# A change to a kernel

A Trainium2 kernel in raw Bass. Each change is traced through the code before it is run; then its result is given, and at the end why.

## The inputs

From the reference program:

~~~python
D_MODEL = 1024
BATCH = 1
SEQ = 128
DEPTH = 1
DEC_BATCH = 1
DEC_SEQ = 256
PAST_LEN = 128
GRID_W = 64
D_SSM = 512
SSM_GROUP = 16
N_SSM_GROUPS = D_SSM // SSM_GROUP
SSM_STATE = 64
N_DIR = 2
D_GMLP = D_MODEL - D_SSM
GMLP_HEADS = 4
GMLP_HEAD_DIM = D_GMLP // GMLP_HEADS
CHUNK = 128
D_MIX = D_SSM + D_GMLP
D_IN = D_SSM + 2 * D_GMLP
N_EXPERTS = 16
N_EXPERT_GROUPS = 4
EXPERTS_PER_GROUP = N_EXPERTS // N_EXPERT_GROUPS
TOP_K = 2
D_EXPERT = 512
N_MOD = 6
EPS = 1e-6
DT_MIN = 1e-3
DT_MAX = 1e-1
kernel_name = "hybrid_s5_gmlp_grouped_moe_diffusion_step"
~~~

The reference program's inputs, by name, type and shape:

~~~text
x_prompt: float32 [1, 128, 1024]
x_sample: float32 [1, 256, 1024]
c: float32 [1, 1024]
state_ssm_re: float32 [1, 1, 2, 32, 64]
state_ssm_im: float32 [1, 1, 2, 32, 64]
c_ctx: float32 [1024]
norm1_w: float32 [1, 1024]
norm2_w: float32 [1, 1024]
w_mod: float32 [1, 1024, 6144]
b_mod: float32 [1, 6144]
w_in: float32 [1, 1024, 1536]
ssm_a_re: float32 [1, 2, 32, 64]
ssm_a_im: float32 [1, 2, 32, 64]
ssm_log_dt: float32 [1, 2, 32]
ssm_b_re: float32 [1, 2, 32, 64, 16]
ssm_b_im: float32 [1, 2, 32, 64, 16]
ssm_c_re: float32 [1, 2, 32, 16, 64]
ssm_c_im: float32 [1, 2, 32, 16, 64]
ssm_d: float32 [1, 512]
w_glu: float32 [1, 512, 512]
gmlp_ln_w: float32 [1, 512]
gmlp_ln_b: float32 [1, 512]
gmlp_w_s: float32 [1, 4, 128, 128]
gmlp_b_s: float32 [1, 4, 128]
w_out: float32 [1, 1024, 1024]
router_w: float32 [1024, 16]
router_b: float32 [16]
w_gate: float32 [1, 16, 1024, 512]
w_up: float32 [1, 16, 1024, 512]
w_down: float32 [1, 16, 512, 1024]
final_norm_w: float32 [1024]
~~~

## The kernel

This version passes the check below. Parts that the changes do not touch are left out, as marked.

~~~python
from contextlib import ExitStack
import concourse.bass as bass
from concourse import mybir
F32 = mybir.dt.float32
I32 = mybir.dt.int32
U32 = mybir.dt.uint32
ALU = mybir.AluOpType
ACT = mybir.ActivationFunctionType
AX = mybir.AxisListType
P = 128
D = 1024
KD = D // P
DS = 512
NT = 3
CH = 4
NC = 97
TOK = NC * CH
T0 = [0, 132, 260]
GP = 16
Q = 2 * GP
ROWS = 98
LAT = 33
HEADS = 4
NE = 16
DE = 512
PAIRS = 2 * NT * P
SORTED = PAIRS + P
UNIT = 4096
EPS = 1e-6
PI = 3.141592653589793
BIG = 1.0e30
class Steps:
    def __init__(self, eng, sem):
        self.eng, self.sem, self.n = eng, sem, 0
    def __call__(self, ins):
        ins.then_inc(self.sem, 1)
        self.n += 1
        return self.n
    def settle(self, n=None):
        self.eng.wait_ge(self.sem, self.n if n is None else n)
def build(nc, io):
    ctx = ExitStack()
    with ctx:
        sems = {}
        def S(name):
            if name not in sems:
                sems[name] = ctx.enter_context(nc.semaphore(name))
            return sems[name]
        arena = ctx.enter_context(nc.sbuf_tensor("arena", [P, 9 * UNIT + 16128], F32))
        n_i = ctx.enter_context(nc.sbuf_tensor("n_i", [P, NE], I32))
        off_i = ctx.enter_context(nc.sbuf_tensor("off_i", [P, NE], I32))
        pos_u = ctx.enter_context(nc.sbuf_tensor("pos_u", [P, 8], U32))
        wts = ctx.enter_context(nc.sbuf_tensor("wts", [P, 8], F32))
        psum = ctx.enter_context(nc.psum_tensor("psum", [P, 8, 512], F32))
        bank = [psum[:, i, :] for i in range(8)]
        def view(off, *dims):
            n = 1
            for x in dims:
                n *= x
            v = arena[:, off:off + n]
            if len(dims) == 2:
                v = v.rearrange("p (a b) -> p a b", a=dims[0])
            if len(dims) == 3:
                v = v.rearrange("p (a b c) -> p a b c", a=dims[0], b=dims[1])
            if len(dims) == 4:
                v = v.rearrange("p (a b c d) -> p a b c d", a=dims[0], b=dims[1], c=dims[2])
            return v
        def slot(s):
            return s * UNIT
        F = 9 * UNIT
        X = view(F, NT, D)
        h1T = view(F + 3072, KD, TOK)
        yT = h1T
        U = view(F + 6176, GP, NC)
        L = view(F + 7728, GP, P)
# ... lines 76 to 80 left out
        BT = view(slot(7), 2, Q, 16)
        Bb = view(slot(7) + 1024, 2, Q, 16)
        Cbd = view(slot(8) + 2048, 2, Q, 32)
        CA = view(slot(3), 2, Q, P)
        BB = [view(slot(5), Q, P), view(slot(2), Q, P)]
        rawB = arena[0:64, slot(6):slot(6) + 2048]
        rawC = arena[0:64, F + 7728:F + 7728 + 2048]
        CT = view(F + 9776, 2, Q, 16)
# ... lines 89 to 91 left out
        V = view(slot(5), 2 * ROWS, 32)
# ... lines 93 to 101 left out
        mrow1 = arena[0:2, slot(8):slot(8) + 2048]
        n2rows = view(F + 13872, D)
        mrow = arena[0:2, slot(2) + 1024:slot(2) + 4096]
        g2rows = view(F + 10240, 2, D)
        h2 = view(slot(6), NT, D)
        h2T = view(F + 3072, KD, NT * P)
        hsr = view(slot(7), 6, D)
        hTs = view(F + 3072, KD, SORTED)
        ystage = view(F + 12288, D)
        actT = view(F + 13312, 4, P)
        sg = view(F + 13824, 2, P)
        picked = view(slot(3), NT, 2, D)
        fnw = view(slot(5), D)
        cur = [F + 14928]
        def small(*dims):
            n = 1
            for x in dims:
                n *= x
            v = view(cur[0], *dims)
            cur[0] += n
            assert cur[0] <= F + 16128
            return v
        ident = small(P)
# ... lines 125 to 137 left out
        def temp(*dims):
            n = 1
            for x in dims:
                n *= x
            v = view(pc[0], *dims)
            pc[0] += n
            assert pc[0] <= slot(7)
            return v
# ... lines 146 to 159 left out
        hsd = nc.dram_tensor("sorted_tokens", (SORTED, D), F32, kind="Internal").ap()
        modd = nc.dram_tensor("modulation_rows", (6, 2, D), F32, kind="Internal").ap()
        ysd = nc.dram_tensor("sorted_outputs", (SORTED, D), F32, kind="Internal").ap()
# ... lines 163 to 165 left out
        wg = io["w_gate"][0].rearrange("e (k p) n -> p e k n", p=P)
        wu = io["w_up"][0].rearrange("e (k p) n -> p e k n", p=P)
        wd = io["w_down"][0].rearrange("e (k p) n -> p e k n", p=P)
        def mod_half(m, h):
            return ("mod", 2 * m + h, w_mod[:, :, m * D + h * 512:m * D + h * 512 + 512])
        def in_part(n):
            return ("in", n, w_in[:, :, n * 512:n * 512 + 512])
        units = [mod_half(0, 0), mod_half(0, 1), mod_half(1, 0), mod_half(1, 1), in_part(0), in_part(1), in_part(2)] \
            + [mod_half(m, h) for m in (2, 4, 3, 5) for h in range(2)]
        RING = 2
        NPRE = 13
        GROUPS = 3
        EROUNDS = NE // GROUPS
        def chunk_dst(t, b):
            return U[32 * t:32 * t + 32, b:GP:4, :]
        def chunk_src(t, b):
            return psum[32 * b:32 * b + 32, 0:4, 0:TOK].rearrange("p c (j t) -> p t c j", t=CH)[:, t, :, :]
        def eunits(g):
            return view(slot(3 * g), KD, 512), view(slot(3 * g + 1), KD, 512), view(slot(3 * g + 2), 4, D)
        router_w = view(slot(6) + 3840, KD, NE)
        rbrow = view(slot(6) + 3968, NE)
        rc = [slot(6) + 3072]
        def rtemp(*dims):
            n = 1
            for x in dims:
                n *= x
            v = view(rc[0], *dims)
            rc[0] += n
            assert rc[0] <= slot(6) + 3840
            return v
# ... lines 196 to 201 left out
        desc_i = rtemp(NE).bitcast(I32)
        sgm = view(slot(6), 4, TOK)
        xtmp = view(F + 6176 + 2048, 512)
        FAM = "abc"
        block = ctx.enter_context(nc.Block())
        @block.sync
        def _(sp):
            def prologue_unit(i):
                if i >= RING:
                    sp.wait_ge(S("unit_used"), i - RING + 1)
                sp.dma_start(view(slot(i % RING), KD, 512), units[i][2]).then_inc(S(f"unit_in{i % RING}"), 16)
            sp.wait_ge(S("vec_in"), 5 * 16)
            prologue_unit(0)
# ... lines 215 to 236 left out
                sp.dma_start(wout[h], w_out[:, :, h * 512:h * 512 + 512]).then_inc(S("wout_in"), 16)
            for i in range(9, 15):
                prologue_unit(i)
            def load(g, e):
                for name, dst, w in zip(("gate", "up", "down"), eunits(g), (wg, wu, wd)):
                    if not isinstance(e, int) or e >= GROUPS:
                        for f in FAM:
                            if name == "gate":
                                sp.wait_ge(S(f"act_done_{f}"), (e - (GROUPS - 1)) * 4)
                            if name == "down":
                                sp.wait_ge(S(f"evac_v_{f}"), (e - (GROUPS - 1)) + 1)
                    src = w[:, e, :, :] if isinstance(e, int) else \
                        w[:, bass.ds(e, 1), :, :].rearrange("p o k n -> p (o k) n")
                    sp.dma_start(dst, src).then_inc(S(f"{name}_in{g}"), 16)
            sp.wait_ge(S("y_ready"), 4)
            sp.wait_ge(S("modd_in2"), 16)
            sp.dma_start(g1rows.rearrange("p a b -> p (a b)"),
                         modd[2].rearrange("s d -> (s d)").partition_broadcast(P)).then_inc(S("g1_in"), 16)
            sp.wait_ge(S("states_copied"), 1)
            load(1, 1)
            sp.wait_ge(S("yt_done"), 4)
            sp.dma_start(n2rows, io["norm2_w"][0].partition_broadcast(P)).then_inc(S("n2_in"), 16)
            for i, m in enumerate((4, 3)):
                sp.wait_ge(S(f"modd_in{m}"), 16)
                sp.dma_start(abrows[:, i].rearrange("p a b -> p (a b)"),
                             modd[m].rearrange("s d -> (s d)").partition_broadcast(P)).then_inc(S("ab_in"), 16)
            sp.wait_ge(S("unit_used"), 15)
            sp.wait_ge(S("modd_in5"), 16)
            load(0, 0)
            for t in range(6):
                if t == 0:
                    sp.wait_ge(S("tok_sent"), 16 * 7)
                sp.dma_start(hsr[:, t, :], hsd[t * P:(t + 1) * P, :]).then_inc(S(f"hs_in{t}"), 16)
            sp.wait_ge(S("hs_ready"), 12)
            sp.dma_start(g2rows.rearrange("p a b -> p (a b)"),
                         modd[5].rearrange("s d -> (s d)").partition_broadcast(P)).then_inc(S("g2_in"), 16)
            sp.wait_ge(S("routed"), 1)
            load(2, 2)
            with sp.Fori(1, EROUNDS) as r:
                for g in range(GROUPS):
                    load(g, r * GROUPS + g)
            load(0, NE - 1)
            for f in FAM:
                sp.wait_ge(S(f"evac_v_{f}"), NE - 2 + 1)
            sp.dma_start(fnw, io["final_norm_w"].partition_broadcast(P)).then_inc(S("fnw_in"), 16)
            sp.wait_ge(S("states_copied"), 1)
            for ri, name in enumerate(("out_re", "out_im")):
                dst = io[name].rearrange("a b d (g t) n -> (a b d g) (t n)", t=2)
                sp.dma_start(dst, statesT[32 * ri:32 * ri + 32, :]).then_inc(S("out_done"), 16)
            for t in range(NT):
                sp.wait_ge(S("final_done"), t + 1)
                dst = io["out_p"][0] if t == 0 else io["out_s"][0, (t - 1) * P:t * P, :]
                sp.dma_start(dst, X[:, t, :]).then_inc(S("out_done"), 16)
            sp.wait_ge(S("out_done"), 16 * 5)
        @block.tensor
        def _(pe):
# ... lines 293 to 295 left out
            pe.wait_ge(S("d_in"), 4 * 16)
            tr(bank[7][:, 0:96], vrows[0:96, :], ident[0:96, 0:96]).then_inc(S("vec_ready"), 1)
            pe.wait_ge(S("a_in"), 4 * 16)
            tr(bank[6][:, 0:P], arow[:, :], ident[:, :])
            pe.wait_ge(S("adt_done"), 1)
            tr(bank[6][:, P:P + 64], adrow[0:64, :], ident[0:64, 0:64]).then_inc(S("acol_ready"), 1)
            def unit_wait(i):
                pe.wait_ge(S(f"unit_in{i % RING}"), 16 * (i // RING + 1))
                return view(slot(i % RING), KD, 512)
            def modulation(i, b, bias):
                w = unit_wait(i)
                out = bank[b][0:2, :]
                for k in range(KD):
                    last = mm(out, sil[:, k, :], w[:, k, :], start=(k == 0), stop=(k == KD - 1 and not bias))
                if bias:
                    last.then_inc(S("unit_used"), 1)
                    for kk in range(4):
                        c = 32 + 4 * units[i][1] + kk
                        last = mm(out[:, kk * P:(kk + 1) * P], vecT[:, c:c + 1].broadcast_to([P, 2]), ident[:, :],
                                  start=False, stop=(kk == 3))
                return last
# ... lines 317 to 347 left out
            def z_columns(w, c, out):
                for k in range(KD):
                    last = mm(out, w[:, k, c * P:(c + 1) * P], h1T[:, k, :], start=(k == 0), stop=(k == KD - 1))
                return last
# ... lines 352 to 484 left out
            for n in range(12):
                t, h = divmod(n, 2)
                pe.wait_ge(S(f"hs_in{t}"), 16)
                if n >= 4:
                    pe.wait_ge(S("hs_copied_a") if n % 2 == 0 else S("hs_copied_v"), (n - 4) // 2 + 1)
                for kk in range(4):
                    k = 4 * h + kk
                    last = tr(bank[n % 4][:, kk * P:(kk + 1) * P], hsr[:, t, k * P:(k + 1) * P], ident[:, :])
                last.then_inc(S("hs_ready"), 1)
            pe.wait_ge(S("hs_copied_a"), 6)
            pe.wait_ge(S("hs_copied_v"), 6)
            pe.wait_ge(S("pad_done"), 1)
            pe.wait_ge(S("int_done"), 1)
            def one_pass(f, e, g, width, start):
                wgt, wup, wdn = eunits(g)
                for j in range(4):
                    for c, w in ((0, wgt), (P, wup)):
                        for k in range(KD):
                            last = mm(bank[j][:, c:c + width], w[:, k, j * P:(j + 1) * P],
                                      hTs[:, k, bass.ds(start, width)], start=(k == 0), stop=(k == KD - 1))
                    last.then_inc(S(f"gu_ready_{f}"), 1)
            def down(f, e, g, width):
                wdn = eunits(g)[2]
                for h in range(2):
                    for j in range(4):
                        last = mm(bank[4 + h][0:width, :], actT[:, j, 0:width], wdn[:, j, h * 512:h * 512 + 512],
                                  start=(j == 0), stop=(j == 3))
                    last.then_inc(S(f"down_ready_{f}"), 1)
            def expert(e, g, round_):
                n = pe.value_load(n_i[0:1, bass.ds(e, 1)], min_val=0, max_val=NT * P)
                start = pe.value_load(off_i[0:1, bass.ds(e, 1)], min_val=0, max_val=PAIRS)
                pe.wait_ge(S(f"gate_in{g}"), 16 * (round_ + 1))
                pe.wait_ge(S(f"up_in{g}"), 16 * (round_ + 1))
                with pe.If(n > 64):
                    one_pass("a", e, g, P, start)
                with pe.Else():
                    one_pass("a", e, g, 64, start)
                pe.wait_ge(S(f"down_in{g}"), 16 * (round_ + 1))
                pe.wait_ge(S("act_done_a"), (e + 1) * 4)
                for x in FAM:
                    pe.wait_ge(S(f"evac_a_{x}"), e + 1)
                    pe.wait_ge(S(f"evac_v_{x}"), e + 1)
                with pe.If(n > 64):
                    down("a", e, g, P)
                with pe.Else():
                    down("a", e, g, 64)
                for i, (f, before) in enumerate((("b", "a"), ("c", "b"))):
                    with pe.If(n > P * (i + 1)):
                        first = pe.value_load(off_i[0:1, bass.ds(e, 1)], min_val=0, max_val=PAIRS - P * (i + 1))
                        one_pass(f, e, g, P, first + P * (i + 1))
                        pe.wait_ge(S(f"act_done_{f}"), (e + 1) * 4)
                        pe.wait_ge(S(f"evac_a_{before}"), e + 2)
                        pe.wait_ge(S(f"evac_v_{before}"), e + 2)
                        down(f, e, g, P)
                    with pe.Else():
                        pe.sem_inc(S(f"gu_ready_{f}"), 4)
                        pe.sem_inc(S(f"down_ready_{f}"), 2)
            with pe.Fori(0, EROUNDS) as r:
                for g in range(GROUPS):
                    expert(r * GROUPS + g, g, r)
            expert(NE - 1, 0, EROUNDS)
        @block.scalar
        def _(act):
            A = nc.scalar.activation
            a = Steps(act, S("act_own"))
            for r0, src in ((0, io["c_ctx"].rearrange("(k p) -> k p", p=P)),
# ... lines 551 to 553 left out
                            (32, io["b_mod"][0].rearrange("(k p) -> k p", p=P))):
                act.dma_start(vrows[r0:r0 + src.shape[0], :], src).then_inc(S("vec_in"), 16)
            for t in range(NT):
                src = io["x_prompt"][0] if t == 0 else io["x_sample"][0, (t - 1) * P:t * P, :]
                act.dma_start(X[:, t, :], src).then_inc(S("x_in"), 16)
            act.wait_ge(S("dt_in"), 32)
            A(dtr[0:64, 0:2], dtr[0:64, 0:2], ACT.Exp).then_inc(S("dt_ready"), 1)
# ... lines 561 to 566 left out
            def first_rows(i):
                act.wait_ge(S("unit_used"), i + 1)
                A(mrow1[:, i * 512:(i + 1) * 512], bank[(4, 7)[i % 2]][0:2, :], ACT.Copy).then_inc(S("mrow_done"), 1)
# ... lines 570 to 613 left out
            def ln_root():
                act.wait_ge(S("ln_var"), 1)
                A(st[:, 16:19], st[:, 12:15], ACT.Sqrt, bias=epsc[:, 0:1]).then_inc(S("ln_root"), 1)
# ... lines 617 to 644 left out
            for n in range(6):
                act.wait_ge(S("h2t_ready"), n + 1)
                t, h = divmod(n, 2)
                A(h2T[:, 4 * h:4 * h + 4, t * P:(t + 1) * P], bank[n % 4][:, :].rearrange("p (a b) -> p a b", a=4),
                  ACT.Copy).then_inc(S("h2t_copied"), 1)
            act.wait_ge(S("logits_ready"), 1)
            A(r1.rearrange("p a b -> p (a b)"), bank[4][:, 0:NT * NE], ACT.Exp, scale=-1.0).then_inc(S("exp_done"), 1)
            for n in range(0, 12, 2):
                act.wait_ge(S("hs_ready"), n + 1)
                t, h = divmod(n, 2)
                A(hTs[:, 4 * h:4 * h + 4, t * P:(t + 1) * P], bank[n % 4][:, :].rearrange("p (a b) -> p a b", a=4),
                  ACT.Copy).then_inc(S("hs_copied_a"), 1)
            act.wait_ge(S("int_done"), 1)
            act.wait_ge(S("tok_sent"), 16 * 7)
            for f in FAM:
                act.sem_inc(S(f"evac_a_{f}"), 1)
                act.sem_inc(S(f"written_{f}"), 16)
            def one_pass(f, e, i, start):
                for j in range(4):
                    act.wait_ge(S(f"gu_ready_{f}"), e * 4 + j + 1)
                    if j >= 2:
                        act.wait_ge(S(f"act_done_{f}"), e * 4 + j - 1)
                    A(sg[:, j % 2, :], bank[j][:, 0:P], ACT.Silu).then_inc(S(f"silu_done_{f}"), 1)
                act.wait_ge(S(f"down_ready_{f}"), e * 2 + 1)
                if f == "a":
                    for x in FAM:
                        act.wait_ge(S(f"written_{x}"), (e + 1) * 16)
                else:
                    act.wait_ge(S("written_a" if f == "b" else "written_b"), (e + 2) * 16)
                A(ystage[:, 0:512], bank[4][:, :], ACT.Copy).then_inc(S(f"evac_a_{f}"), 1)
                act.wait_ge(S(f"evac_a_{f}"), e + 2)
                act.wait_ge(S(f"evac_v_{f}"), e + 2)
                act.dma_start(ysd[bass.ds(start + P * i, P), :], ystage[:, :]).then_inc(S(f"written_{f}"), 16)
            def expert(e):
                start = act.value_load(off_i[0:1, bass.ds(e, 1)], min_val=0, max_val=PAIRS)
                one_pass("a", e, 0, start)
                for i, f in enumerate("bc", 1):
                    n = act.value_load(n_i[0:1, bass.ds(e, 1)], min_val=0, max_val=NT * P)
                    with act.If(n > P * i):
                        start = act.value_load(off_i[0:1, bass.ds(e, 1)], min_val=0, max_val=PAIRS - P * i)
                        one_pass(f, e, i, start)
                    with act.Else():
                        act.sem_inc(S(f"silu_done_{f}"), 4)
                        act.sem_inc(S(f"evac_a_{f}"), 1)
                        act.sem_inc(S(f"written_{f}"), 16)
            with act.Fori(0, NE) as e:
                expert(e)
            for t in range(NT):
                act.wait_ge(S("x2_done"), t + 1)
                a(A(picked[:, t, 0, :], X[:, t, :], ACT.Square, accum_out=st[:, t:t + 1]))
# ... lines 695 to 698 left out
        def _(dve):
            V_ = nc.vector
            d = Steps(dve, S("dve_own"))
            def v(ins):
                d(ins)
                d.settle()
# ... lines 705 to 735 left out
            def cmul(o, x, y):
                d(tt(tp[0][:, :], x[:, 0, :], y[:, 0, :], ALU.mult))
                d(tt(tp[1][:, :], x[:, 1, :], y[:, 1, :], ALU.mult))
                d(tt(tp[2][:, :], x[:, 0, :], y[:, 1, :], ALU.mult))
                v(tt(tp[3][:, :], x[:, 1, :], y[:, 0, :], ALU.mult))
                d(tt(o[:, 0, :], tp[0][:, :], tp[1][:, :], ALU.subtract))
                v(tt(o[:, 1, :], tp[2][:, :], tp[3][:, :], ALU.add))
# ... lines 743 to 768 left out
            def over_h(x, n=16):
                return x.unsqueeze(2).broadcast_to([P, Q, n])
            def halves(o, in0, in1, op):
                for g in range(2):
                    part = slice(64 * g, 64 * g + 64)
                    d(tt(o[part, :, 16 * g:16 * g + 16], in0[part], in1[part], op))
# ... lines 775 to 846 left out
            def row_pair(f, b):
                return V[:, f:b + 1:b - f, :].rearrange("p d (i g) -> p d i g", i=2)
# ... lines 849 to 923 left out
            def first_max(o, x, n, prio, scratch):
                v(V_.tensor_reduce(q1[:, 0:NT], x, AX.X, ALU.max))
                v(tt(scratch, x, q1[:, 0:NT].unsqueeze(2).broadcast_to([P, NT, n]), ALU.is_equal))
                v(tt(scratch, scratch, prio, ALU.mult))
                v(V_.tensor_reduce(q1[:, 0:NT], scratch, AX.X, ALU.max))
                v(tt(o, scratch, q1[:, 0:NT].unsqueeze(2).broadcast_to([P, NT, n]), ALU.is_equal))
# ... lines 930 to 957 left out
                v(V_.tensor_reduce(q1[:, 0:NT], o, AX.X, ALU.add))
                v(cp(pos_u[:, c:c + 3], q1[:, 0:NT]))
            dve.sem_inc(S("routed"), 1)
            for n in range(1, 12, 2):
                dve.wait_ge(S("hs_ready"), n + 1)
                t, h = divmod(n, 2)
                cp(hTs[:, 4 * h:4 * h + 4, t * P:(t + 1) * P],
                   bank[n % 4][:, :].rearrange("p (a b) -> p a b", a=4)).then_inc(S("hs_copied_v"), 1)
            for f in FAM:
                dve.sem_inc(S(f"evac_v_{f}"), 1)
            def one_pass(f, e):
                for j in range(4):
                    dve.wait_ge(S(f"silu_done_{f}"), e * 4 + j + 1)
                    tt(actT[:, j, :], sg[:, j % 2, :], bank[j][:, P:2 * P], ALU.mult).then_inc(S(f"act_done_{f}"), 1)
                dve.wait_ge(S(f"down_ready_{f}"), e * 2 + 2)
                if f == "a":
                    for x in FAM:
                        dve.wait_ge(S(f"written_{x}"), (e + 1) * 16)
                else:
                    dve.wait_ge(S("written_a" if f == "b" else "written_b"), (e + 2) * 16)
                cp(ystage[:, 512:D], bank[5][:, :]).then_inc(S(f"evac_v_{f}"), 1)
            def expert(e):
                one_pass("a", e)
                for i, f in enumerate("bc"):
                    n = dve.value_load(n_i[0:1, bass.ds(e, 1)], min_val=0, max_val=NT * P)
                    with dve.If(n > P * (i + 1)):
                        one_pass(f, e)
                    with dve.Else():
                        dve.sem_inc(S(f"act_done_{f}"), 4)
                        dve.sem_inc(S(f"evac_v_{f}"), 1)
            with dve.Fori(0, NE) as e:
                expert(e)
            dve.wait_ge(S("g2_in"), 16)
            for t in range(NT):
                dve.wait_ge(S(f"picked_in{t}"), 32)
# ... lines 993 to 1004 left out
        def _(pool):
            G = nc.gpsimd
            p = Steps(pool, S("pool_own"))
            def w(ins):
                p(ins)
                p.settle()
# ... lines 1011 to 1051 left out
            G.tensor_copy(desc[:, :], desc_i).then_inc(S("tri_done"), 1)
            pool.wait_ge(S("rw_in"), 32)
            pool.wait_ge(S("n2_in"), 16)
            pool.wait_ge(S("ab_in"), 32)
            w(G.tensor_scalar(abrows[:, 0], abrows[:, 0], 1.0, None, ALU.add))
            G.tensor_tensor(abrows[:, 0], abrows[:, 0], n2rows[:, :].unsqueeze(1).broadcast_to([P, 2, D]),
                            ALU.mult).then_inc(S("a2_done"), 1)
            pool.wait_ge(S("routed"), 1)
            for k in range(2):
                for t in range(NT):
                    pool.indirect_dma_start(
                        out=hsd, out_offset=bass.IndirectOffsetOnAxis(ap=pos_u[:, 3 * k + t:3 * k + t + 1], axis=0),
                        in_=h2[:, t, :], in_offset=None).then_inc(S("tok_sent"), 16)
            pool.dma_start(ysd[PAIRS:SORTED, :], h2[:, 0, :]).then_inc(S("tok_sent"), 16)
            G.memset(hTs[:, :, PAIRS:SORTED], 0.0).then_inc(S("pad_done"), 1)
            for f in FAM:
                pool.wait_ge(S(f"written_{f}"), 16 * (NE + 1))
            for t in range(NT):
                for k in range(2):
                    pool.indirect_dma_start(
# ... lines 1072 to 1074 left out
IN_NAMES = ["x_prompt", "x_sample", "c", "state_ssm_re", "state_ssm_im", "c_ctx", "norm1_w", "norm2_w", "w_mod",
# ... lines 1076 to 1078 left out
OUTS = [("out_p", (1, 128, 1024)), ("out_s", (1, 256, 1024)), ("out_re", (1, 1, 2, 32, 64)),
        ("out_im", (1, 1, 2, 32, 64))]
def kernel(**inputs):
# ... lines 1082 to 1086 left out
    for name in IN_NAMES:
        a = np.ascontiguousarray(inputs[name])
        arrays[f"in_{name}"] = a
        io[name] = nc.dram_tensor(f"in_{name}", a.shape, mybir.dt.from_np(a.dtype), kind="ExternalInput").ap()
    for name, shape in OUTS:
        io[name] = nc.dram_tensor(name, shape, F32, kind="ExternalOutput").ap()
# ... lines 1093 to 1096 left out
~~~

## The check

Each version is built for the chip and then run in the instruction-level simulator with its race detector on. The run must end, and the outputs must be finite and agree with the reference within bounds. A version can fail by a data race, a semaphore race, a deadlock, NaN or inf, wrong values, a read of memory that it has not written, or a refusal by the build. The simulator fills memory that was never written with NaN and refuses most reads of bytes that still belong to an earlier tile. The race detector takes semaphore waits and drains, with what follows from them, as order. Queue order serves between TensorE's matmuls and transposes, except in the row-tile case below; on another engine it does not order a compute instruction's write after an earlier compute instruction's read, whatever the distance. It also counts as data races, when nothing orders them, two engines on one PSUM bank and 32-partition quadrant, reads included; two matmuls from different row tiles of one tiling mode into one bank and quadrant; and two Pool instructions in which different Q7 cores both read or both write the same 16 partitions, the cores being counted from each operand's start partition. A wait on an engine's compute instruction covers its earlier compute instructions. Most reads of SBUF or PSUM bytes last written under another tensor's name are refused, padding included.

## Change 1, to the kernel above

~~~diff
--- before.py
+++ after.py
@@ -2,6 +2,7 @@
 import concourse.bass as bass
 from concourse import mybir
 F32 = mybir.dt.float32
+F32R = mybir.dt.float32r
 I32 = mybir.dt.int32
 U32 = mybir.dt.uint32
 ALU = mybir.AluOpType
@@ -47,6 +48,7 @@
                 sems[name] = ctx.enter_context(nc.semaphore(name))
             return sems[name]
         arena = ctx.enter_context(nc.sbuf_tensor("arena", [P, 9 * UNIT + 16128], F32))
+        arena_base = nc.sbuf_base - (9 * UNIT + 16128) * 4
         n_i = ctx.enter_context(nc.sbuf_tensor("n_i", [P, NE], I32))
         off_i = ctx.enter_context(nc.sbuf_tensor("off_i", [P, NE], I32))
         pos_u = ctx.enter_context(nc.sbuf_tensor("pos_u", [P, 8], U32))
@@ -102,16 +104,30 @@
         mrow1 = arena[0:2, slot(8):slot(8) + 2048]
         n2rows = view(F + 13872, D)
         mrow = arena[0:2, slot(2) + 1024:slot(2) + 4096]
-        g2rows = view(F + 10240, 2, D)
+        g2rows = view(slot(0), 2, D)
         h2 = view(slot(6), NT, D)
         h2T = view(F + 3072, KD, NT * P)
         hsr = view(slot(7), 6, D)
-        hTs = view(F + 3072, KD, SORTED)
-        ystage = view(F + 12288, D)
-        actT = view(F + 13312, 4, P)
-        sg = view(F + 13824, 2, P)
+        sg = view(F + 13312, DE)
+        hidden = view(F + 13824, DE)
+        ystage = view(F + 13824, D)
         picked = view(slot(3), NT, 2, D)
-        fnw = view(slot(5), D)
+        fnw = view(slot(1), D)
+        def split_pair(name, off, *dims):
+            n = 1
+            for x in dims:
+                n *= x
+            return [nc.alloc_sbuf_tensor_at(f"{name}_{part}", [P, *dims], F32R, offset=arena_base + 4 * (off + i * n))
+                    for i, part in enumerate(("hi", "lo"))]
+        def overlay(name, off, *dims):
+            return nc.alloc_sbuf_tensor_at(name, [P, *dims], F32, offset=arena_base + 4 * off)
+        raw = {"gate": overlay("gate_raw", slot(0), KD, DE), "up": overlay("up_raw", slot(1), KD, DE),
+               "down": overlay("down_raw", slot(2), 4, D)}
+        hTs = overlay("sorted_rows", F + 3072, KD, SORTED)
+        wsplit = {"gate": split_pair("gate", slot(3), KD, DE), "up": split_pair("up", slot(5), KD, DE),
+                  "down": split_pair("down", slot(7), 4, D)}
+        xs = split_pair("x", F + 10240, KD, P)
+        hs = split_pair("hidden", F + 12288, 4, P)
         cur = [F + 14928]
         def small(*dims):
             n = 1
@@ -174,14 +190,10 @@
             + [mod_half(m, h) for m in (2, 4, 3, 5) for h in range(2)]
         RING = 2
         NPRE = 13
-        GROUPS = 3
-        EROUNDS = NE // GROUPS
         def chunk_dst(t, b):
             return U[32 * t:32 * t + 32, b:GP:4, :]
         def chunk_src(t, b):
             return psum[32 * b:32 * b + 32, 0:4, 0:TOK].rearrange("p c (j t) -> p t c j", t=CH)[:, t, :, :]
-        def eunits(g):
-            return view(slot(3 * g), KD, 512), view(slot(3 * g + 1), KD, 512), view(slot(3 * g + 2), 4, D)
         router_w = view(slot(6) + 3840, KD, NE)
         rbrow = view(slot(6) + 3968, NE)
         rc = [slot(6) + 3072]
@@ -202,7 +214,12 @@
         desc_i = rtemp(NE).bitcast(I32)
         sgm = view(slot(6), 4, TOK)
         xtmp = view(F + 6176 + 2048, 512)
-        FAM = "abc"
+        def fam(p):
+            return "first" if p == 0 else "more"
+        def nth(p, e):
+            return e if p == 0 else e * 2 + p - 1
+        def before(p, e):
+            return ([("first", e + 1), ("more", e * 2 + 1)], [("first", e + 2)], [("more", e * 2 + 2)])[p]
         block = ctx.enter_context(nc.Block())
         @block.sync
         def _(sp):
@@ -237,23 +254,17 @@
                 sp.dma_start(wout[h], w_out[:, :, h * 512:h * 512 + 512]).then_inc(S("wout_in"), 16)
             for i in range(9, 15):
                 prologue_unit(i)
-            def load(g, e):
-                for name, dst, w in zip(("gate", "up", "down"), eunits(g), (wg, wu, wd)):
-                    if not isinstance(e, int) or e >= GROUPS:
-                        for f in FAM:
-                            if name == "gate":
-                                sp.wait_ge(S(f"act_done_{f}"), (e - (GROUPS - 1)) * 4)
-                            if name == "down":
-                                sp.wait_ge(S(f"evac_v_{f}"), (e - (GROUPS - 1)) + 1)
-                    src = w[:, e, :, :] if isinstance(e, int) else \
-                        w[:, bass.ds(e, 1), :, :].rearrange("p o k n -> p (o k) n")
-                    sp.dma_start(dst, src).then_inc(S(f"{name}_in{g}"), 16)
+            def load(name, e):
+                if not isinstance(e, int) or e > 0:
+                    sp.wait_ge(S(f"{name}_lo"), e * 2)
+                w = {"gate": wg, "up": wu, "down": wd}[name]
+                src = w[:, e, :, :] if isinstance(e, int) else \
+                    w[:, bass.ds(e, 1), :, :].rearrange("p o k n -> p (o k) n")
+                sp.dma_start(raw[name][:, :, :], src).then_inc(S(f"{name}_in"), 16)
             sp.wait_ge(S("y_ready"), 4)
             sp.wait_ge(S("modd_in2"), 16)
             sp.dma_start(g1rows.rearrange("p a b -> p (a b)"),
                          modd[2].rearrange("s d -> (s d)").partition_broadcast(P)).then_inc(S("g1_in"), 16)
-            sp.wait_ge(S("states_copied"), 1)
-            load(1, 1)
             sp.wait_ge(S("yt_done"), 4)
             sp.dma_start(n2rows, io["norm2_w"][0].partition_broadcast(P)).then_inc(S("n2_in"), 16)
             for i, m in enumerate((4, 3)):
@@ -262,22 +273,23 @@
                              modd[m].rearrange("s d -> (s d)").partition_broadcast(P)).then_inc(S("ab_in"), 16)
             sp.wait_ge(S("unit_used"), 15)
             sp.wait_ge(S("modd_in5"), 16)
-            load(0, 0)
+            for name in ("gate", "up", "down"):
+                load(name, 0)
+            load("gate", 1)
             for t in range(6):
                 if t == 0:
                     sp.wait_ge(S("tok_sent"), 16 * 7)
                 sp.dma_start(hsr[:, t, :], hsd[t * P:(t + 1) * P, :]).then_inc(S(f"hs_in{t}"), 16)
-            sp.wait_ge(S("hs_ready"), 12)
+            with sp.Fori(1, NE - 1) as e:
+                load("up", e)
+                load("down", e)
+                load("gate", e + 1)
+            load("up", NE - 1)
+            load("down", NE - 1)
+            sp.wait_ge(S("gate_lo"), 2 * NE)
             sp.dma_start(g2rows.rearrange("p a b -> p (a b)"),
                          modd[5].rearrange("s d -> (s d)").partition_broadcast(P)).then_inc(S("g2_in"), 16)
-            sp.wait_ge(S("routed"), 1)
-            load(2, 2)
-            with sp.Fori(1, EROUNDS) as r:
-                for g in range(GROUPS):
-                    load(g, r * GROUPS + g)
-            load(0, NE - 1)
-            for f in FAM:
-                sp.wait_ge(S(f"evac_v_{f}"), NE - 2 + 1)
+            sp.wait_ge(S("up_lo"), 2 * NE)
             sp.dma_start(fnw, io["final_norm_w"].partition_broadcast(P)).then_inc(S("fnw_in"), 16)
             sp.wait_ge(S("states_copied"), 1)
             for ri, name in enumerate(("out_re", "out_im")):
@@ -493,56 +505,58 @@
                 last.then_inc(S("hs_ready"), 1)
             pe.wait_ge(S("hs_copied_a"), 6)
             pe.wait_ge(S("hs_copied_v"), 6)
-            pe.wait_ge(S("pad_done"), 1)
             pe.wait_ge(S("int_done"), 1)
-            def one_pass(f, e, g, width, start):
-                wgt, wup, wdn = eunits(g)
+            for f in ("first", "more"):
+                pe.sem_inc(S(f"down_done_{f}"), 1)
+            def split_product(out, x, w, k, c, first, last):
+                mm(out, x[0][:, k, :], w[0][:, k, c], start=first, stop=False)
+                mm(out, x[0][:, k, :], w[1][:, k, c], start=False, stop=False)
+                return mm(out, x[1][:, k, :], w[0][:, k, c], start=False, stop=last)
+            def one_pass(p, e):
+                f, i = fam(p), nth(p, e)
+                pe.wait_ge(S(f"x_lo_{f}"), i + 1)
+                for k in range(KD):
+                    if p == 0 and k % 4 == 0:
+                        pe.wait_ge(S("gate_lo"), e * 2 + k // 4 + 1)
+                    last = split_product(bank[0][:, :], xs, wsplit["gate"], k, slice(0, DE), k == 0, k == KD - 1)
+                last.then_inc(S(f"gate_done_{f}"), 1)
+                for half in range(2):
+                    for k in range(KD):
+                        if p == 0 and half == 0 and k % 4 == 0:
+                            pe.wait_ge(S("up_lo"), e * 2 + k // 4 + 1)
+                        last = split_product(bank[(1, 6)[half]][:, 0:DE // 2], xs, wsplit["up"], k,
+                                             slice(half * DE // 2, half * DE // 2 + DE // 2), k == 0, k == KD - 1)
+                    last.then_inc(S(f"up_done_{f}"), 1)
+                for half in range(2):
+                    pe.wait_ge(S(f"mul_done_{f}"), i * 2 + half + 1)
+                    for j in range(2):
+                        c = (2 * half + j) * P
+                        last = tr(bank[2 + half][:, j * P:(j + 1) * P], hidden[:, c:c + P], ident[:, :])
+                    last.then_inc(S(f"tr_done_{f}"), 1)
+                for x, count in before(p, e):
+                    pe.wait_ge(S(f"evac_a_{x}"), count)
+                    pe.wait_ge(S(f"evac_v_{x}"), count)
                 for j in range(4):
-                    for c, w in ((0, wgt), (P, wup)):
-                        for k in range(KD):
-                            last = mm(bank[j][:, c:c + width], w[:, k, j * P:(j + 1) * P],
-                                      hTs[:, k, bass.ds(start, width)], start=(k == 0), stop=(k == KD - 1))
-                    last.then_inc(S(f"gu_ready_{f}"), 1)
-            def down(f, e, g, width):
-                wdn = eunits(g)[2]
-                for h in range(2):
-                    for j in range(4):
-                        last = mm(bank[4 + h][0:width, :], actT[:, j, 0:width], wdn[:, j, h * 512:h * 512 + 512],
-                                  start=(j == 0), stop=(j == 3))
-                    last.then_inc(S(f"down_ready_{f}"), 1)
-            def expert(e, g, round_):
+                    if j % 2 == 0:
+                        pe.wait_ge(S(f"h_lo_{f}"), i * 2 + j // 2 + 1)
+                    if p == 0 and j % 2 == 0:
+                        pe.wait_ge(S("down_lo"), e * 2 + j // 2 + 1)
+                    for h in range(2):
+                        last = split_product(bank[4 + h][:, :], hs, wsplit["down"], j,
+                                             slice(h * 512, h * 512 + 512), j == 0, j == 3)
+                last.then_inc(S(f"down_done_{f}"), 1)
+            def skipped(f):
+                pe.sem_inc(S(f"gate_done_{f}"), 1)
+                pe.sem_inc(S(f"up_done_{f}"), 2)
+                pe.sem_inc(S(f"down_done_{f}"), 1)
+            with pe.Fori(0, NE) as e:
                 n = pe.value_load(n_i[0:1, bass.ds(e, 1)], min_val=0, max_val=NT * P)
-                start = pe.value_load(off_i[0:1, bass.ds(e, 1)], min_val=0, max_val=PAIRS)
-                pe.wait_ge(S(f"gate_in{g}"), 16 * (round_ + 1))
-                pe.wait_ge(S(f"up_in{g}"), 16 * (round_ + 1))
-                with pe.If(n > 64):
-                    one_pass("a", e, g, P, start)
-                with pe.Else():
-                    one_pass("a", e, g, 64, start)
-                pe.wait_ge(S(f"down_in{g}"), 16 * (round_ + 1))
-                pe.wait_ge(S("act_done_a"), (e + 1) * 4)
-                for x in FAM:
-                    pe.wait_ge(S(f"evac_a_{x}"), e + 1)
-                    pe.wait_ge(S(f"evac_v_{x}"), e + 1)
-                with pe.If(n > 64):
-                    down("a", e, g, P)
-                with pe.Else():
-                    down("a", e, g, 64)
-                for i, (f, before) in enumerate((("b", "a"), ("c", "b"))):
-                    with pe.If(n > P * (i + 1)):
-                        first = pe.value_load(off_i[0:1, bass.ds(e, 1)], min_val=0, max_val=PAIRS - P * (i + 1))
-                        one_pass(f, e, g, P, first + P * (i + 1))
-                        pe.wait_ge(S(f"act_done_{f}"), (e + 1) * 4)
-                        pe.wait_ge(S(f"evac_a_{before}"), e + 2)
-                        pe.wait_ge(S(f"evac_v_{before}"), e + 2)
-                        down(f, e, g, P)
+                one_pass(0, e)
+                for p in (1, 2):
+                    with pe.If(n > P * p):
+                        one_pass(p, e)
                     with pe.Else():
-                        pe.sem_inc(S(f"gu_ready_{f}"), 4)
-                        pe.sem_inc(S(f"down_ready_{f}"), 2)
-            with pe.Fori(0, EROUNDS) as r:
-                for g in range(GROUPS):
-                    expert(r * GROUPS + g, g, r)
-            expert(NE - 1, 0, EROUNDS)
+                        skipped("more")
         @block.scalar
         def _(act):
             A = nc.scalar.activation
@@ -649,46 +663,102 @@
                   ACT.Copy).then_inc(S("h2t_copied"), 1)
             act.wait_ge(S("logits_ready"), 1)
             A(r1.rearrange("p a b -> p (a b)"), bank[4][:, 0:NT * NE], ACT.Exp, scale=-1.0).then_inc(S("exp_done"), 1)
+            def split_hi(name, e):
+                act.wait_ge(S(f"{name}_in"), (e + 1) * 16)
+                c = raw[name].shape[1] // 2
+                for half in range(2):
+                    A(wsplit[name][0][:, half * c:(half + 1) * c, :], raw[name][:, half * c:(half + 1) * c, :],
+                      ACT.Copy).then_inc(S(f"{name}_hi"), 1)
+            act.wait_ge(S("y_ready"), 4)
+            split_hi("gate", 0)
+            act.wait_ge(S("tok_sent"), 16 * 7)
+            act.wait_ge(S("routed"), 1)
+            split_hi("up", 0)
             for n in range(0, 12, 2):
                 act.wait_ge(S("hs_ready"), n + 1)
                 t, h = divmod(n, 2)
                 A(hTs[:, 4 * h:4 * h + 4, t * P:(t + 1) * P], bank[n % 4][:, :].rearrange("p (a b) -> p a b", a=4),
                   ACT.Copy).then_inc(S("hs_copied_a"), 1)
             act.wait_ge(S("int_done"), 1)
-            act.wait_ge(S("tok_sent"), 16 * 7)
-            for f in FAM:
+            for f in ("first", "more"):
                 act.sem_inc(S(f"evac_a_{f}"), 1)
                 act.sem_inc(S(f"written_{f}"), 16)
-            def one_pass(f, e, i, start):
-                for j in range(4):
-                    act.wait_ge(S(f"gu_ready_{f}"), e * 4 + j + 1)
-                    if j >= 2:
-                        act.wait_ge(S(f"act_done_{f}"), e * 4 + j - 1)
-                    A(sg[:, j % 2, :], bank[j][:, 0:P], ACT.Silu).then_inc(S(f"silu_done_{f}"), 1)
-                act.wait_ge(S(f"down_ready_{f}"), e * 2 + 1)
-                if f == "a":
-                    for x in FAM:
-                        act.wait_ge(S(f"written_{x}"), (e + 1) * 16)
-                else:
-                    act.wait_ge(S("written_a" if f == "b" else "written_b"), (e + 2) * 16)
+            act.wait_ge(S("pad_done"), 1)
+            act.wait_ge(S("hs_copied_v"), 6)
+            def stage_x(p, e, start):
+                A(xs[0][:, :, :], hTs[:, :, bass.ds(start + P * p, P)], ACT.Copy).then_inc(S(f"x_hi_{fam(p)}"), 1)
+            def silu(p, e):
+                f = fam(p)
+                act.wait_ge(S(f"gate_done_{f}"), nth(p, e) + 1)
+                A(sg[:, :], bank[0][:, :], ACT.Silu).then_inc(S(f"silu_done_{f}"), 1)
+            def hidden_hi(p, e):
+                f, i = fam(p), nth(p, e)
+                for half in range(2):
+                    act.wait_ge(S(f"tr_done_{f}"), i * 2 + half + 1)
+                    A(hs[0][:, 2 * half:2 * half + 2, :],
+                      bank[2 + half][:, 0:2 * P].rearrange("p (a b) -> p a b", a=2),
+                      ACT.Copy).then_inc(S(f"h_hi_{f}"), 1)
+            def evacuate(p, e, start):
+                f, i = fam(p), nth(p, e)
+                act.wait_ge(S(f"down_done_{f}"), i + 2)
                 A(ystage[:, 0:512], bank[4][:, :], ACT.Copy).then_inc(S(f"evac_a_{f}"), 1)
-                act.wait_ge(S(f"evac_a_{f}"), e + 2)
-                act.wait_ge(S(f"evac_v_{f}"), e + 2)
-                act.dma_start(ysd[bass.ds(start + P * i, P), :], ystage[:, :]).then_inc(S(f"written_{f}"), 16)
-            def expert(e):
+                act.wait_ge(S(f"evac_a_{f}"), i + 2)
+                act.wait_ge(S(f"evac_v_{f}"), i + 2)
+                act.dma_start(ysd[bass.ds(start + P * p, P), :], ystage[:, :]).then_inc(S(f"written_{f}"), 16)
+            def skipped(f):
+                act.sem_inc(S(f"evac_a_{f}"), 1)
+                act.sem_inc(S(f"written_{f}"), 16)
+                act.sem_inc(S(f"x_hi_{f}"), 1)
+                act.sem_inc(S(f"silu_done_{f}"), 1)
+                act.sem_inc(S(f"h_hi_{f}"), 2)
+            def expert(e, more):
+                n = act.value_load(n_i[0:1, bass.ds(e, 1)], min_val=0, max_val=NT * P)
                 start = act.value_load(off_i[0:1, bass.ds(e, 1)], min_val=0, max_val=PAIRS)
-                one_pass("a", e, 0, start)
-                for i, f in enumerate("bc", 1):
-                    n = act.value_load(n_i[0:1, bass.ds(e, 1)], min_val=0, max_val=NT * P)
-                    with act.If(n > P * i):
-                        start = act.value_load(off_i[0:1, bass.ds(e, 1)], min_val=0, max_val=PAIRS - P * i)
-                        one_pass(f, e, i, start)
+                for x, count in before(0, e):
+                    act.wait_ge(S(f"down_done_{x}"), count)
+                split_hi("down", e)
+                silu(0, e)
+                def next_x():
+                    act.wait_ge(S("up_done_first"), e * 2 + 2)
+                    nxt = act.value_load(off_i[0:1, bass.ds(e + 1, 1)], min_val=0, max_val=PAIRS)
+                    stage_x(0, e + 1, nxt)
+                with act.If(n > P):
+                    hidden_hi(0, e)
+                    evacuate(0, e, start)
+                    s1 = act.value_load(off_i[0:1, bass.ds(e, 1)], min_val=0, max_val=PAIRS - P)
+                    stage_x(1, e, s1)
+                    silu(1, e)
+                    hidden_hi(1, e)
+                    evacuate(1, e, s1)
+                    with act.If(n > 2 * P):
+                        s2 = act.value_load(off_i[0:1, bass.ds(e, 1)], min_val=0, max_val=PAIRS - 2 * P)
+                        stage_x(2, e, s2)
+                        silu(2, e)
+                        hidden_hi(2, e)
+                        evacuate(2, e, s2)
                     with act.Else():
-                        act.sem_inc(S(f"silu_done_{f}"), 4)
-                        act.sem_inc(S(f"evac_a_{f}"), 1)
-                        act.sem_inc(S(f"written_{f}"), 16)
-            with act.Fori(0, NE) as e:
-                expert(e)
+                        skipped("more")
+                    if more:
+                        for x, count in before(0, e + 1):
+                            act.wait_ge(S(f"down_done_{x}"), count)
+                        split_hi("gate", e + 1)
+                        next_x()
+                        split_hi("up", e + 1)
+                with act.Else():
+                    if more:
+                        split_hi("gate", e + 1)
+                    hidden_hi(0, e)
+                    if more:
+                        next_x()
+                        split_hi("up", e + 1)
+                    evacuate(0, e, start)
+                    skipped("more")
+                    skipped("more")
+            first = act.value_load(off_i[0:1, 0:1], min_val=0, max_val=PAIRS)
+            stage_x(0, 0, first)
+            with act.Fori(0, NE - 1) as e:
+                expert(e, True)
+            expert(NE - 1, False)
             for t in range(NT):
                 act.wait_ge(S("x2_done"), t + 1)
                 a(A(picked[:, t, 0, :], X[:, t, :], ACT.Square, accum_out=st[:, t:t + 1]))
@@ -958,35 +1028,88 @@
                 v(V_.tensor_reduce(q1[:, 0:NT], o, AX.X, ALU.add))
                 v(cp(pos_u[:, c:c + 3], q1[:, 0:NT]))
             dve.sem_inc(S("routed"), 1)
+            def split_lo(name, e, halves=(0, 1)):
+                c = raw[name].shape[1] // 2
+                for half in halves:
+                    dve.wait_ge(S(f"{name}_hi"), e * 2 + half + 1)
+                    k = slice(half * c, (half + 1) * c)
+                    tt(wsplit[name][1][:, k, :], raw[name][:, k, :], wsplit[name][0][:, k, :].bitcast(F32),
+                       ALU.subtract).then_inc(S(f"{name}_lo"), 1)
+            split_lo("gate", 0)
+            split_lo("up", 0)
             for n in range(1, 12, 2):
                 dve.wait_ge(S("hs_ready"), n + 1)
                 t, h = divmod(n, 2)
                 cp(hTs[:, 4 * h:4 * h + 4, t * P:(t + 1) * P],
                    bank[n % 4][:, :].rearrange("p (a b) -> p a b", a=4)).then_inc(S("hs_copied_v"), 1)
-            for f in FAM:
+            for f in ("first", "more"):
                 dve.sem_inc(S(f"evac_v_{f}"), 1)
-            def one_pass(f, e):
-                for j in range(4):
-                    dve.wait_ge(S(f"silu_done_{f}"), e * 4 + j + 1)
-                    tt(actT[:, j, :], sg[:, j % 2, :], bank[j][:, P:2 * P], ALU.mult).then_inc(S(f"act_done_{f}"), 1)
-                dve.wait_ge(S(f"down_ready_{f}"), e * 2 + 2)
-                if f == "a":
-                    for x in FAM:
-                        dve.wait_ge(S(f"written_{x}"), (e + 1) * 16)
-                else:
-                    dve.wait_ge(S("written_a" if f == "b" else "written_b"), (e + 2) * 16)
-                cp(ystage[:, 512:D], bank[5][:, :]).then_inc(S(f"evac_v_{f}"), 1)
-            def expert(e):
-                one_pass("a", e)
-                for i, f in enumerate("bc"):
-                    n = dve.value_load(n_i[0:1, bass.ds(e, 1)], min_val=0, max_val=NT * P)
-                    with dve.If(n > P * (i + 1)):
-                        one_pass(f, e)
+            def stage_x(p, e, start):
+                dve.wait_ge(S(f"x_hi_{fam(p)}"), nth(p, e) + 1)
+                tt(xs[1][:, :, :], hTs[:, :, bass.ds(start + P * p, P)], xs[0][:, :, :].bitcast(F32),
+                   ALU.subtract).then_inc(S(f"x_lo_{fam(p)}"), 1)
+            def hidden_values(p, e):
+                f, i = fam(p), nth(p, e)
+                dve.wait_ge(S(f"silu_done_{f}"), i + 1)
+                for x, count in before(p, e):
+                    dve.wait_ge(S(f"written_{x}"), count * 16)
+                for half in range(2):
+                    c = slice(half * DE // 2, half * DE // 2 + DE // 2)
+                    dve.wait_ge(S(f"up_done_{f}"), i * 2 + half + 1)
+                    tt(hidden[:, c], sg[:, c], bank[(1, 6)[half]][:, 0:DE // 2], ALU.mult).then_inc(S(f"mul_done_{f}"), 1)
+                for half in range(2):
+                    dve.wait_ge(S(f"h_hi_{f}"), i * 2 + half + 1)
+                    tt(hs[1][:, 2 * half:2 * half + 2, :],
+                       bank[2 + half][:, 0:2 * P].rearrange("p (a b) -> p a b", a=2),
+                       hs[0][:, 2 * half:2 * half + 2, :].bitcast(F32), ALU.subtract).then_inc(S(f"h_lo_{f}"), 1)
+            def evacuate(p, e):
+                dve.wait_ge(S(f"down_done_{fam(p)}"), nth(p, e) + 2)
+                cp(ystage[:, 512:D], bank[5][:, :]).then_inc(S(f"evac_v_{fam(p)}"), 1)
+            def skipped(f):
+                dve.sem_inc(S(f"evac_v_{f}"), 1)
+                dve.sem_inc(S(f"x_lo_{f}"), 1)
+                dve.sem_inc(S(f"mul_done_{f}"), 2)
+                dve.sem_inc(S(f"h_lo_{f}"), 2)
+            def expert(e, more):
+                n = dve.value_load(n_i[0:1, bass.ds(e, 1)], min_val=0, max_val=NT * P)
+                split_lo("down", e)
+                def next_x():
+                    nxt = dve.value_load(off_i[0:1, bass.ds(e + 1, 1)], min_val=0, max_val=PAIRS)
+                    stage_x(0, e + 1, nxt)
+                with dve.If(n > P):
+                    hidden_values(0, e)
+                    evacuate(0, e)
+                    s1 = dve.value_load(off_i[0:1, bass.ds(e, 1)], min_val=0, max_val=PAIRS - P)
+                    stage_x(1, e, s1)
+                    hidden_values(1, e)
+                    evacuate(1, e)
+                    with dve.If(n > 2 * P):
+                        s2 = dve.value_load(off_i[0:1, bass.ds(e, 1)], min_val=0, max_val=PAIRS - 2 * P)
+                        stage_x(2, e, s2)
+                        hidden_values(2, e)
+                        evacuate(2, e)
                     with dve.Else():
-                        dve.sem_inc(S(f"act_done_{f}"), 4)
-                        dve.sem_inc(S(f"evac_v_{f}"), 1)
-            with dve.Fori(0, NE) as e:
-                expert(e)
+                        skipped("more")
+                    if more:
+                        split_lo("gate", e + 1)
+                        next_x()
+                        split_lo("up", e + 1)
+                with dve.Else():
+                    if more:
+                        split_lo("gate", e + 1, (0,))
+                    hidden_values(0, e)
+                    if more:
+                        split_lo("gate", e + 1, (1,))
+                        next_x()
+                        split_lo("up", e + 1)
+                    evacuate(0, e)
+                    skipped("more")
+                    skipped("more")
+            first = dve.value_load(off_i[0:1, 0:1], min_val=0, max_val=PAIRS)
+            stage_x(0, 0, first)
+            with dve.Fori(0, NE - 1) as e:
+                expert(e, True)
+            expert(NE - 1, False)
             dve.wait_ge(S("g2_in"), 16)
             for t in range(NT):
                 dve.wait_ge(S(f"picked_in{t}"), 32)
@@ -1064,8 +1187,8 @@
                         in_=h2[:, t, :], in_offset=None).then_inc(S("tok_sent"), 16)
             pool.dma_start(ysd[PAIRS:SORTED, :], h2[:, 0, :]).then_inc(S("tok_sent"), 16)
             G.memset(hTs[:, :, PAIRS:SORTED], 0.0).then_inc(S("pad_done"), 1)
-            for f in FAM:
-                pool.wait_ge(S(f"written_{f}"), 16 * (NE + 1))
+            for x, count in before(0, NE):
+                pool.wait_ge(S(f"written_{x}"), 16 * count)
             for t in range(NT):
                 for k in range(2):
                     pool.indirect_dma_start(
~~~

### Trace

1. The diff, in order.
- `F32R` and `arena_base` are added. `g2rows` moves to slot 0 and `fnw` to slot 1. `sg`, `hidden` and `ystage` move within F+13312 to F+14848.
- New tensors at fixed addresses: raw weights in slots 0-2, hi/lo pairs in slots 3-8, `hTs` at F+3072, `xs` at F+10240, `hs` at F+12288.
- `GROUPS`, `eunits` and `FAM` go. `fam`, `nth` and `before` come, with families "first" and "more".
- SP: `load(name, e)` paced by `{name}_lo`; the early `load(1, 1)` and its `states_copied` wait go.
- PE: three F32R products per k, banks 0, 1, 6, transposes in 2-3, down in 4-5.
- ACT: hi copies, x staging, SiLU, hidden hi, evacuation. DVE: lo subtractions, multiply, evacuation. Pool: final waits through `before(0, NE)`.

2. Do the fixed addresses overlap? A weight unit is 8*512 = 4096 floats, so the pairs fill slots 3/4, 5/6 and 7/8. `hTs` is 8*896 = 7168, F+3072 to F+10240. `xs` ends at F+12288, `hs` at F+13312, `sg` at F+13824, `ystage` at F+14848, below `cur` at F+14928. Among the expert loop's buffers, only `hidden` and `ystage` share bytes. No large memory is added.

3. Who writes each new name before its read? Raw weights are written by DMA under the same handle. `hTs` gets 768 columns from twelve copies and 128 from the memset, all through `hTs`; a window at start 768 ends at 896. Hi tensors are ACT outputs and lo tensors DVE outputs. `hidden`, `sg`, `ystage`, `g2rows`, `fnw` and `picked` are written and read through arena. Names are consistent.

4. Are the operands legal? Products take F32R on both sides, with 512 or 256 output columns of fp32 in one bank. The `h_lo` subtraction has one PSUM input and one SBUF input. The hidden transpose is plain fp32 with `ident`. The Trainium skill does not say what the builder requires of F32R producers; here each one writes an F32R output.

5. Slots 3-6 at first use. ACT writes slot 3 after `y_ready` 4 and `gate_in` 16, the latter behind `unit_used` 15. Slot 5 waits for `tok_sent` 112 and `routed`; slot 6 (`h2`, router temps) waits for `up_hi`, which follows these. Does the dropped `states_copied` wait matter? Its increment is in left-out lines. ACT has by then passed `logits_ready`, far downstream of the mixing stage, so an order is plausible but not fully visible.

6. Slots 7-8. `hsr` occupies slot 7 to slot 8+2048. `split_hi("down", 0)` follows `hs_copied_v` 6, whose last copy waited for `hs_ready` 12, so PE has read all of `hsr`.

7. ACT reads `hTs` in `stage_x(0, 0)`. Are its own copies complete? Its waits are `pad_done` and `hs_copied_v` 6. PE at n=10 needed `hs_copied_a` 4, so copies for n=8 and n=10 are not covered, being columns 512-767. Expert 0's window should begin at 0 (the offset computation is left out), and its columns 0-127 come from n=0, covered at n=4, and n=1, covered by `hs_copied_v` 6. Expert 1's window follows `up_done_first`, and PE had waited for `hs_copied_a` 6. With start 0 this closes.

8. Raw weight ring. The e=0 loads need nothing, and `load("gate", 1)` waits `gate_lo` 2. Trip e=1: up waits 2, down waits 2, gate for 2 waits 4. Trip e=14 loads gate 15 at `gate_lo` 30; then up and down 15 wait 30. Every lo follows its hi, so both readers are done before the refill. At the end `gate_lo` 32 frees slot 0 for `g2rows` and `up_lo` 32 frees slot 1 for `fnw`.

9. Can the common branch, n ≤ 128, deadlock? ACT: down hi, SiLU, gate hi of e+1, hidden hi, x of e+1, up hi, evacuate. DVE: down lo, gate lo half 0, multiply, `h_lo`, gate lo half 1, x lo, up lo, evacuate. PE transposes need `mul_done`, and DVE needs only SiLU, `up_done` and earlier `written`. ACT's next x needs `up_done_first` 2e+2, which PE gives before the down product. `down_lo` 2e+2 precedes on DVE. All waits resolve. Expert 15 omits the next-expert parts.

10. Split buffers. Gate hi of e+1 follows SiLU, which waited `gate_done_first` e+1. Up hi follows `up_done_first` 2e+2. Down hi waits `down_done` at `before(0, e)`. `xs[0]` is rewritten after `up_done_first`, and PE had waited for `x_lo`. `hs[0]` waits for a new `tr_done`, behind the previous down product on PE. Each reader is covered.

11. PSUM. Bank 0's next write waits `x_lo`, behind ACT's SiLU through `x_hi` and behind DVE's reads of 1 and 6. In banks 2 and 3, DVE's read waits `h_hi` of that half, after ACT's read of that bank. Bank 4 is ACT's and bank 5 DVE's, and PE waits both evacuations. No shared bank is unordered.

12. `hidden` under `ystage`: DVE waits `written` before the multiply, so the previous DMA has read the bytes. Evacuation waits `down_done`, behind the transposes. The overlapping `ysd` rows of successive passes are ordered by the same wait. Counts: start 1, e=0 waits first 1, more 1; e=1 waits 2 and 3; Pool's last waits are 17 and 33, matching 16+1 and 32+1.

13. Middle branch, 128 < n ≤ 256. DVE runs `evacuate(1, e)`, whose `cp` increments `evac_v_more`, and then at once `skipped("more")` does `dve.sem_inc(S("evac_v_more"), 1)`. ACT waits for `evac_v_more` 2e+2. Which increment meets it? The Trainium skill's PSUM page says a sequencer instruction's increment waits only for dispatch, not for completion. So the skip can satisfy a wait meant for the copy. PE has the same shape: the last down matmul increments `down_done_more`, then `pe.sem_inc` on it follows directly. The old families b and c kept separate semaphores, so this is new. It is a semaphore race whenever the branch runs.

14. Does that branch run? There are 768 pairs over 16 experts, a mean of 48. More than 128 needs 2.7 times the mean. The old code's 64-column path points to small experts. With every n ≤ 128, both skips follow one another with no pending "more" instruction, and waits on "more" need all the increments. The router's inputs are not given, so a skewed expert is possible.

15. Forecast. The common path closes on every buffer traced. The riskiest access there is ACT's first `hTs` read, closed by the wait for `hs_copied_v` 6 and window start 0. The only fault found is the shared "more" counters, reached only by an expert with 129 to 256 tokens. At a mean of 48 that branch is the less likely one, so a pass is expected, with a semaphore race as the main alternative.

Verdict before the run: it passes the check (chance of passing: 62 in 100).

### Result

The version deadlocked.

~~~text
DeadlockException: Deadlock detected!
simulate(): machine quiescent with 44 timeline(s) still parked — deadlock:
  core 0 I-1302: parked on SemWait { wait: SyncWait { sync_type: semaphore, id: 212, ant_name: Some("h_lo_more"), wait_mode: sem_ge_reg, wait_value: None, wait_reg: Some("PE_tmp_1287") }, receive_overhead_ns: 29 }
  core 0 I-1320: park
~~~

## Trying a fix

The message, cut after `I-1320`, parks a PE wait on `h_lo_more`, its count in a register. So an expert above 128 tokens entered `one_pass` as "more". The wait chain is PE on `h_lo_more`, DVE on `h_hi_more`, ACT's `hidden_hi` on `tr_done_more`. That count is `i * 2 + half + 1`, with `i` numbering skipped passes too, yet the added PE `skipped` never raises `tr_done_more`. At first use by expert e ≥ 1, ACT needs 4e + 1 ≥ 5; PE supplies two. A skip must supply 2; the other skips cover their semaphores. Step 13's race also becomes reachable: after pass 1, bare increments of `down_done_more` and `evac_v_more` can stand in for unfinished work. Each producer must first wait for its own pass-1 count.

~~~diff
--- before.py
+++ after.py
@@ -546,7 +546,10 @@
                                              slice(h * 512, h * 512 + 512), j == 0, j == 3)
                 last.then_inc(S(f"down_done_{f}"), 1)
+                if p == 1:
+                    pe.wait_ge(S(f"down_done_{f}"), i + 2)
             def skipped(f):
                 pe.sem_inc(S(f"gate_done_{f}"), 1)
                 pe.sem_inc(S(f"up_done_{f}"), 2)
+                pe.sem_inc(S(f"tr_done_{f}"), 2)
                 pe.sem_inc(S(f"down_done_{f}"), 1)
             with pe.Fori(0, NE) as e:
@@ -1066,4 +1069,6 @@
                 dve.wait_ge(S(f"down_done_{fam(p)}"), nth(p, e) + 2)
                 cp(ystage[:, 512:D], bank[5][:, :]).then_inc(S(f"evac_v_{fam(p)}"), 1)
+                if p == 1:
+                    dve.wait_ge(S(f"evac_v_{fam(p)}"), nth(p, e) + 2)
             def skipped(f):
                 dve.sem_inc(S(f"evac_v_{f}"), 1)
~~~

Every "more" pass now adds two to `tr_done_more`, run or skipped, so ACT's counts are met. The two new waits ask for 2e + 2, one initial increment plus 2e earlier passes plus pass 1, all issued already, so they cannot deadlock. They put the skip's increments after the counted ones. `written_more` needs no such wait, since its next wait counts both increments. The remaining risk is a race or a value error past the deadlock, chiefly in left-out lines. Chance of passing: 77 in 100.

The patched version passed the check.

The pass confirms that with the missing credit and both waits the simulated run ends cleanly; it does not prove either wait alone, and the patched version was not run on a chip. The patch cures the fault and keeps the change. When n > 256, pass 2's `x_lo_more` and `x_hi_more` waits already follow pass 1's down products and copies, so the new waits add no order there. "Each producer must first wait" is too strong: separate semaphores per pass would serve too.

## Why change 1 failed

Where a threshold counts skipped passes as well, every skip has to add what a pass adds. That rule comes from the code's own index, `nth(p, e)`. Before the change, the PE's `Else` credited `gu_ready` by 4 and `down_ready` by 2, the two semaphores that its passes raised; the new passes raise four, and the new skip credited all but `tr_done`. A chip would hang too, since no instruction supplies the missing increments.

A second rule covers the shared counters: an increment that a wait does not count, but that could stand in for one that it counts, has to be ordered after that wait or after the increments that it counts.

The trace in hindsight. Step 9 traced deadlock for n ≤ 128, where no engine waits on `tr_done_more`. Step 13 entered the larger branch but examined adjacent increments, and step 12 recounted `written`. No step set the PE's `skipped` beside `hidden_hi`'s wait. Listing each "more" semaphore against its skip credits would have shown the gap.

Step 14 discounted the branch from a mean of 48. The average does not bound one expert, and the kernel carries code for n > 256. Step 15 then expected a pass, with a semaphore race as the main alternative; the hang needs only a taken "more" pass after a skipped one, and an expert above 256 tokens can meet it too.

Step 13's race was real in the code for `evac_v_more` and `down_done_more`: a skip's increment could stand in for a pending copy or matmul. The patched version waits for pass 1's own increment, at 2e + 2, before the skip can follow. The same pattern on `written_more` is harmless: after a skipped pass 2, the next wait, in DVE for the next expert or in Pool at the end, counts both the DMA's increment and the skip's. The `tr_done` credit was not run without the two waits.

To carry over. When optional passes share semaphores and thresholds are computed from the pass index, list every semaphore waited on in the pass and check that its skip path adds the same amount. Trace a taken pass after a skipped one, whatever the average load suggests.
